# A change to a kernel

A Trainium2 kernel in Tile. Each change is traced through the code before it is run; then its result is given, and at the end why.

## The inputs

From the reference program:

~~~python
D_MODEL = 1024
BATCH = 1
SEQ = 256
DEPTH = 2
N_META = 16
N_MIXERS = 2
POOL_WINDOWS = (2, 4, 8, 16)
N_POOL_GROUPS = len(POOL_WINDOWS)
POOL_GROUP = D_MODEL // N_POOL_GROUPS
DIFF_HEAD_DIM = 64
DIFF_HEADS = D_MODEL // (2 * DIFF_HEAD_DIM)
D_FF = 256 * ((8 * D_MODEL // 3 + 255) // 256)
Q_BLOCK = 128
EPS = 1e-6
N_POOL_LAYERS = (DEPTH + 1) // 2
N_ATTN_LAYERS = DEPTH // 2
kernel_name = 'hybrid_pool_diffattn_macaron'
_drawn_inputs = setup_inputs
def setup_inputs(seed: int = 0) -> dict:
    key = jax.random.key(seed)
    ks = jax.random.split(key, 20)
    f32 = jnp.float32
    nrm = lambda k, s, sc: jax.random.normal(k, s, f32) * sc
    gain = lambda k, s: 1.0 + 0.02 * jax.random.normal(k, s, f32)
    NP, NA = N_POOL_LAYERS, N_ATTN_LAYERS
    return {
        'x': jax.random.normal(ks[0], (BATCH, SEQ, D_MODEL), f32),
        'meta_tokens': nrm(ks[1], (N_META, D_MODEL), 1.0),
        'ffn_norm_pre': gain(ks[2], (DEPTH, 2, D_MODEL)),
        'ffn_norm_post': gain(ks[3], (DEPTH, 2, D_MODEL)),
        'ffn_w1': nrm(ks[4], (DEPTH, 2, D_MODEL, D_FF), D_MODEL ** -0.5),
        'ffn_w3': nrm(ks[5], (DEPTH, 2, D_MODEL, D_FF), D_MODEL ** -0.5),
        'ffn_w2': nrm(ks[6], (DEPTH, 2, D_FF, D_MODEL), D_FF ** -0.5),
        'mix_norm_pre': gain(ks[7], (DEPTH, D_MODEL)),
        'mix_norm_post': gain(ks[8], (DEPTH, D_MODEL)),
        'pool_w': nrm(ks[9], (NP, N_POOL_GROUPS, POOL_GROUP, POOL_GROUP), POOL_GROUP ** -0.5),
        'pool_b': nrm(ks[10], (NP, N_POOL_GROUPS, POOL_GROUP), 0.01),
        'pool_scale': 1.0 + 0.1 * jax.random.normal(ks[11], (NP, D_MODEL), f32),
        'attn_w_qkv': nrm(ks[12], (NA, D_MODEL, 3 * D_MODEL), D_MODEL ** -0.5),
        'attn_w_o': nrm(ks[13], (NA, D_MODEL, D_MODEL), D_MODEL ** -0.5),
        'attn_lambda_q1': nrm(ks[14], (NA, DIFF_HEAD_DIM), 0.1),
        'attn_lambda_k1': nrm(ks[15], (NA, DIFF_HEAD_DIM), 0.1),
        'attn_lambda_q2': nrm(ks[16], (NA, DIFF_HEAD_DIM), 0.1),
        'attn_lambda_k2': nrm(ks[17], (NA, DIFF_HEAD_DIM), 0.1),
        'attn_subln': gain(ks[18], (NA, 2 * DIFF_HEAD_DIM)),
    }
def setup_inputs(seed=0):
    import zlib
    import numpy as np
    out = dict(_drawn_inputs(seed))
    spreads = {}
    factors = {'ffn_norm_post': 3.119,
     'attn_lambda_q1': 200.0,
     'attn_subln': 200.0,
     'mix_norm_pre': 3.01,
     'mix_norm_post': 3.499}
    for name, (base, spread) in spreads.items():
        noise = np.random.default_rng([zlib.crc32(name.encode()), seed]).standard_normal(out[name].shape)
        drawn = base * np.exp(spread * noise) if base else spread * noise
        out[name] = __import__('jax').numpy.asarray(drawn.astype(out[name].dtype))
    for name, factor in factors.items():
        out[name] = (out[name] * factor).astype(out[name].dtype)
    return out
~~~

## The kernel

This version passes the check below. Parts that the changes do not touch are left out, as marked.

~~~python
import math
from contextlib import ExitStack
import concourse.bass as bass
import concourse.tile as tile
from concourse import mybir
from concourse._compat import with_exitstack
from concourse.masks import make_identity
F32 = mybir.dt.float32
F32R = mybir.dt.float32r
AF = mybir.ActivationFunctionType
ALU = mybir.AluOpType
ENG = mybir.EngineType
PSUM = bass.MemoryType.PSUM
P = 128
D = 1024
NK = D // P
NMETA = 16
SEQ = 256
L = NMETA + SEQ
FF = 2816
NB = FF // P
H = 8
HD = 64
EPS = 1e-6
WINDOWS = (2, 4, 8, 16)
NEG = -3.0e38
LAMBDA_INIT = 0.8 - 0.6 * math.exp(-0.3)
UNIT = 1024
W2_CUT = (8, 7, 7)
RAW_BUFS = 6
WT_BUFS = 8
# ... lines 32 to 38 stand in the diff
        self.raws, self.parts = {}, {}
        self.loaded = self.highs = self.done = self.used = 0
    def _load(self):
        u = self.loaded
        src, n = self.units[u][:2]
        self.raws[u] = self.raw_pool.tile([P, UNIT], F32, tag="raw", name="raw")
        self.nc.sync.dma_start(out=self.raws[u][:, :n], in_=src)
        self.loaded += 1
    def load_ahead(self):
        while self.loaded < min(len(self.units), self.done + RAW_BUFS):
            self._load()
    def _high(self):
        u = self.highs
        if u == len(self.units):
# ... lines 53 to 62 stand in the diff
            if u == len(self.units):
                return
# ... lines 65 to 78 stand in the diff
        self.used += 1
        return self.parts.pop(u)
    def refill(self, limit=1, held=0):
        self.split(max(0, min(limit, self.used - held + WT_BUFS - SLACK - self.done)))
@with_exitstack
def trunk(ctx, tc, ht, w13a, w13b, w2t, w2n, wqkva, wqkv, wo, wp, vec, lamv, mask, band, fix, gpost, out):
    nc = tc.nc
    ctx.enter_context(tc.manual_schedule(engines={ENG.PE, ENG.Activation, ENG.DVE, ENG.SP}))
    const = ctx.enter_context(tc.tile_pool(name="const", bufs=1))
    act = ctx.enter_context(tc.tile_pool(name="act", bufs=1))
    raw_pool = ctx.enter_context(tc.tile_pool(name="raw", bufs=RAW_BUFS))
# ... lines 90 to 101 stand in the diff
                units.append((w2t[i, j, :, at * P:(at + m) * P], m * P))
# ... lines 103 to 109 stand in the diff
    units.extend((wqkv[hh, c], 1024) for hh in range(H - 2) for c in range(3))
    units.extend((wo[j], 1024) for j in range(NK))
    units.extend((w13a[3, k], 768) for k in range(NK))
    for b in range(3, NB):
        units.extend(up_units(3, b))
        units.append((w2n[b - 3], 1024))
    units.extend((w2n[b], 1024) for b in range(NB - 3, NB))
    w = Weights(nc, raw_pool, wt, units)
    h = [act.tile([P, L], F32, name=f"h{j}", tag=f"h{j}") for j in range(NK)]
    vt = const.tile([P, C_ALL], F32, name="vt")
# ... lines 120 to 122 left out
    ones = const.tile([P, P], F32, name="ones")
# ... lines 124 to 128 left out
    zero_c = const.tile([P, 1], F32, name="zero_c")
    nc.gpsimd.memset(zero_c, 0.0)
    ident = const.tile([P, P], F32, name="ident")
    make_identity(nc, ident)
    dummy = const.tile([P, 1], F32, name="dummy")
    half = const.tile([P, 32], F32, name="half")
    pbs = const.tile([P, NK], F32, name="pbs")
# ... lines 136 to 142 stand in the diff
        nc.tensor.matmul(out_ap, lhsT=a[1], rhs=b[0], start=False, stop=False)
        nc.tensor.matmul(out_ap, lhsT=a[0], rhs=b[1], start=False, stop=stop)
    def wcol(parts, c, n=P):
# ... lines 146 to 171 stand in the diff
            n = self.n
            t = tmp.tile([P, L], F32, tag="rt", name="rt", bufs=3)
            nc.vector.tensor_tensor(t[:, :n], self.post.bt[j][:, :n], self.post.r[:, :n], ALU.mult)
# ... lines 175 to 181 stand in the diff
                a0, b0 = self.post.ab
                t = tmp.tile([P, L], F32, tag="rt", name="rt", bufs=3)
                nc.vector.tensor_tensor(t[:, :n], b0[:, :n], self.post.r[:, :n], ALU.mult)
                nc.vector.tensor_tensor(hi[:, :n], a0[:, :n], t[:, :n], ALU.add)
                self.product(0)
            nc.vector.tensor_tensor(hj, hj, self.t[:, :n], ALU.add)
            if j:
                nc.scalar.mul(out=hi[:, :n], in_=hj, mul=g)
            sq = tmp.tile([P, L], F32, tag="rsq", name="rsq", bufs=3)
            nc.scalar.activation(out=sq[:, :n], in_=hj, func=AF.Square)
# ... lines 192 to 201 stand in the diff
            n = self.n
            if j == 0:
                return
            acc = tmp.tile([P, L], F32, tag="acc", name="acc")
            prev = self.sq[0] if j == 1 else self.acc
            nc.vector.tensor_tensor(acc[:, :n], prev[:, :n], self.sq[j][:, :n], ALU.add)
            self.acc = acc
    class Start(Residual):
        def tile(self, j):
            hi = act.tile([P, L], F32R, tag=f"xhi{j}", name="xhi")
            lo = act.tile([P, L], F32R, tag=f"xlo{j}", name="xlo")
            g = vt[:, self.g + j:self.g + j + 1]
            nc.scalar.mul(out=hi, in_=h[j], mul=g)
            nc.vector.scalar_tensor_tensor(lo, h[j], g, hi.bitcast(F32), ALU.mult, ALU.subtract)
            sq = tmp.tile([P, L], F32, tag="rsq", name="rsq", bufs=3)
            nc.scalar.activation(out=sq, in_=h[j], func=AF.Square)
            self.sq[j] = sq
# ... lines 219 to 232 stand in the diff
            self.bt[j] = act.tile([P, L], F32, tag=f"bt{j}", name="bt")
            o, g = self.bt[j][:, :self.n], self.gains[:, j:j + 1]
            if bias is None:
                nc.scalar.mul(out=o, in_=y, mul=g)
            elif dve:
                nc.vector.tensor_scalar(o, y, g, bias, ALU.mult, ALU.add)
            else:
                nc.scalar.activation(out=o, in_=y, func=AF.Identity, scale=g, bias=bias)
        def squared(self, j, y, scale=1.0, bias=0.0):
            n = self.n
            sq = tmp.tile([P, L], F32, tag="sq", name="sq")
# ... lines 244 to 248 left out
            else:
                acc = tmp.tile([P, L], F32, tag="pacc", name="pacc")
# ... lines 251 to 258 left out
    class Gate:
        def __init__(self, n, r2, pool, per_block):
            self.n, self.r2, self.pool, self.per_block = n, r2, pool, per_block
            self.parts = {}
# ... lines 263 to 270 left out
        def product(self, b, s, u3):
            n, name = self.n, f"{b}" if self.per_block else ""
            bufs = 1 if self.per_block else 5
            nc.vector.tensor_tensor(s[:, :n], u3[:, :n], s[:, :n], ALU.mult)
            hi = self.pool.tile([P, n], F32R, tag="ghi" + name, name="ghi", bufs=bufs)
            lo = self.pool.tile([P, n], F32R, tag="glo" + name, name="glo", bufs=bufs)
            nc.scalar.copy(out=hi, in_=s[:, :n])
            self.parts[b] = (hi, lo)
            self.left = (lo, s, hi)
        def low(self):
# ... lines 281 to 289 stand in the diff
                left.append(self.left)
# ... lines 291 to 301 stand in the diff
                if k == NK - 1:
                    s2 = bank()
                parts = w.take()
                x = res.x[k]
                for o, (a, c) in enumerate(((0, 0), (1, 0), (0, 1))):
                    for q in range(6):
                        nc.tensor.matmul(us[q][:, :n], lhsT=parts[a][:, q * P:(q + 1) * P], rhs=x[c],
                                         start=k == 0 and o == 0, stop=k == NK - 1 and o == 2)
                    if k == NK - 1 and o == 1:
# ... lines 311 to 317 stand in the diff
            gate.group(us)
            for b in range(3, NB):
                u1, u3 = bank(), bank()
                for c, u in enumerate((u1, u3)):
                    parts = w.take()
                    for k in range(NK):
                        mm3(u[:, :n], wcol(parts, k * P), res.x[k], k == 0, k == NK - 1)
# ... lines 325 to 332 left out
            for j in range(NK):
                y = bank()
                b = 0
                for q, m in enumerate(W2_CUT):
                    parts = w.take()
# ... lines 338 to 343 left out
                if j < NK - 1:
                    post.scaled(j, y[:, :n])
                    if j == 0:
                        post.first()
            post.rms(bank, False)
            post.scaled(NK - 1, y[:, :n])
    def pool_mix(res, ps, post):
# ... lines 351 to 386 stand in the diff
                    nc.vector.scalar_tensor_tensor(zlo[:m], z[q][ti][:m], r2[:m, ti:ti + 1], zhi[:m].bitcast(F32),
                                                   ALU.mult, ALU.subtract)
# ... lines 389 to 411 stand in the diff
                if j == 0:
                    post.first()
            post.rms(bank, True)
            for j in range(5, NK):
                post.scaled(j, ys[j][:, :L], pbg[:, j:j + 1])
    def attention(res, ap, mask_t, nlam, lam, bank_of):
        lam_t, lp, ls = lam
        def bank():
            return bank_of[0]()
# ... lines 421 to 435 stand in the diff
            qf, kf = st[hh]["q"], st[hh]["k"]
            out_s = []
            for c in range(2):
                rows = slice(c * HD, (c + 1) * HD)
                b = bank()
                nc.tensor.matmul(b[:, 0:144], lhsT=qf[rows, :P], rhs=kf[rows, :144], start=True, stop=True)
                nc.tensor.matmul(b[:, 144:144 + L], lhsT=qf[rows, P:], rhs=kf[rows, :], start=True, stop=True)
                out_s.append(b)
            return out_s
# ... lines 445 to 453 stand in the diff
                nc.scalar.mul(out=vh[:m, c * P:(c + 1) * P], in_=b[:m, c * P:(c + 1) * P], mul=rc[:m, c:c + 1])
            st[hh]["vh"] = vh
        def softmax_max(hh, sb):
            mx = ap.tile([P, 4], F32, tag="mx", name="mx")
            es = []
            for c in range(2):
                for i, (s, m, n) in enumerate(((sb[c][:, 0:144], mask_t[:, 128:L], 144), (sb[c][:, 144:144 + L], mask_t, L))):
                    t = ap.tile([P, n], F32, tag=f"sc{c}{i}", name="sc")
                    nc.vector.tensor_tensor_reduce(out=t, in0=s, in1=m, scale=1.0, scalar=NEG, op0=ALU.add, op1=ALU.max,
                                                   accum_out=mx[:, 2 * c + i:2 * c + i + 1])
                    es.append(t)
            nc.vector.tensor_scalar(mx, mx, -(HD ** -0.5), None, ALU.mult)
            st[hh]["es"] = (es, mx)
        def softmax_exp(hh):
            es, mx = st[hh]["es"]
            sm = ap.tile([P, 4], F32, tag="sm", name="sm")
            for q in range(4):
                nc.scalar.activation(out=es[q], in_=es[q], func=AF.Exp, scale=HD ** -0.5, bias=mx[:, q:q + 1],
                                     accum_out=sm[:, q:q + 1])
            st[hh]["sm"] = sm
        def softmax_mix(hh):
            es, sm = st[hh]["es"][0], st[hh]["sm"]
            nc.vector.reciprocal(sm, sm)
            nc.vector.tensor_scalar(sm[:, 2:4], sm[:, 2:4], nlam, None, ALU.mult)
            at = []
            for i, n in ((0, 144), (1, L)):
                p0, p1 = es[i], es[2 + i]
                a = ap.tile([P, n], F32, tag=f"a{i}", name="a", bufs=3)
                nc.vector.tensor_scalar(p1, p1, sm[:, 2 + i:3 + i], None, ALU.mult)
                nc.vector.scalar_tensor_tensor(a, p0, sm[:, i:i + 1], p1, ALU.mult, ALU.add)
                at.append(a)
            st[hh]["a"] = at
        def atrans(hh):
            a0, a1 = st[hh]["a"]
            b1, b2 = bank(), bank()
            nc.tensor.transpose(b1[:, 0:P], a0[:, 16:144], ident)
            nc.tensor.transpose(b1[:, P:2 * P], a1[:, 16:144], ident)
            nc.tensor.transpose(b1[:, 2 * P:3 * P], a1[:, 144:272], ident)
            nc.tensor.transpose(b2[:16, 0:P], a0[:, 0:16], ident)
            nc.tensor.transpose(b2[:16, P:2 * P], a1[:, 0:16], ident)
            at = ap.tile([P, 3 * P], F32, tag="at", name="at")
            am = ap.tile([16, 2 * P], F32, tag="am", name="am")
            nc.scalar.copy(out=at, in_=b1[:, 0:3 * P])
            nc.scalar.copy(out=am, in_=b2[:16, 0:2 * P])
            st[hh]["at"] = (at, am)
        def mix(hh):
            vh = st[hh]["vh"]
            at, am = st[hh]["at"]
            o = bank()
            nc.tensor.matmul(o[:, 0:256], lhsT=vh[:, 0:P], rhs=at[:, 0:256], start=True, stop=False)
            nc.tensor.matmul(o[:, P:256], lhsT=vh[:, P:2 * P], rhs=at[:, 256:384], start=False, stop=False)
            nc.tensor.matmul(o[:, 0:256], lhsT=vh[:16, 2 * P:3 * P], rhs=am, start=False, stop=True)
            sq = ap.tile([P, SEQ], F32, tag="osq", name="osq")
            nc.scalar.activation(out=sq, in_=o[:, :SEQ], func=AF.Square)
            st[hh]["o"] = (o, sq)
        def norm(hh):
            n = SEQ
            o, sq = st[hh]["o"]
            s = bank()
            nc.tensor.matmul(s[:, :n], lhsT=ones_e, rhs=sq, start=True, stop=True)
            y = ap.tile([P, SEQ], F32, tag="oy", name="oy")
            nc.scalar.activation(out=y, in_=s[:, :n], func=AF.Ln, scale=-2.0, bias=eps_c)
            nc.scalar.activation(out=y, in_=y, func=AF.Exp, scale=-0.5)
            st[hh]["n"] = (s, y)
        def scale_o(hh):
# ... lines 519 to 553 stand in the diff
        nc.scalar.activation(out=ls, in_=ls, func=AF.Exp)
        nc.vector.tensor_tensor(nlam, ls[:, 1:2], ls[:, 0:1], ALU.subtract)
        nc.vector.tensor_scalar(nlam, nlam, -LAMBDA_INIT, None, ALU.add)
        for hh in range(2):
            evac_q(hh, us[3 * hh])
# ... lines 559 to 595 stand in the diff
        bank_of[0] = lambda: pu.tile([P, 512], F32, tag="u", name="u")
        n = SEQ
        ys, parts = [], []
        for j in range(4):
            ys.append(py.tile([P, 512], F32, tag="y", name="y"))
            parts.append(w.take())
        def heads(j, lo, hi):
# ... lines 603 to 620 left out
        w.refill(2, held=4)
        for j in range(NK):
            if j >= 4:
                ys.append(py.tile([P, 512], F32, tag="y", name="y"))
# ... lines 625 to 635 left out
    def last_ffn(res, fp, pu, py):
        n = SEQ
        def ubank():
            return pu.tile([P, 512], F32, tag="u", name="u")
        def ybank():
            return py.tile([P, 512], F32, tag="y", name="y")
        gp = fp.tile([P, D], F32, name="gp")
        nc.sync.dma_start(out=gp, in_=gpost)
        nc.gpsimd.tensor_scalar(gp, gp, 0.5, None, ALU.mult)
        us = [ubank() for _ in range(4)] + [ybank() for _ in range(2)]
        for k in range(NK):
            res.tile(k)
            if k == NK - 1:
                s2 = ybank()
            parts = w.take()
            x = xcol(res.x[k], 0, n)
            for o, (a, c) in enumerate(((0, 0), (1, 0), (0, 1))):
                for q in range(6):
                    nc.tensor.matmul(us[q][:, :n], lhsT=parts[a][:, q * P:(q + 1) * P], rhs=x[c],
                                     start=k == 0 and o == 0, stop=k == NK - 1 and o == 2)
                if k == NK - 1 and o == 1:
                    nc.tensor.matmul(s2[:, :n], lhsT=ones, rhs=res.acc[:, :n], start=True, stop=True)
                    for t in range(2):
                        nc.tensor.matmul(s2[:, 300 + t:301 + t], lhsT=res.acc[:, t * P:(t + 1) * P], rhs=ones[:, 0:1],
# ... lines 660 to 666 stand in the diff
        gate.group(us)
        gs = gate.parts
        ys = [[ybank(), ybank()] for _ in range(2)]
        hn = [fp.tile([P, D], F32, name=f"hn{t}", tag=f"hn{t}") for t in range(2)]
        def down(b):
            parts = w.take()
# ... lines 673 to 676 left out
        for b in range(3, NB):
            u1, u3 = ubank(), ubank()
            for c, u in enumerate((u1, u3)):
                parts = w.take()
# ... lines 681 to 685 left out
                else:
                    gate.product(b, s, u3)
                    w.refill(1)
                    gate.low()
            down(b - 3)
            w.refill(1)
            if b in (8, 10, 12, 14):
# ... lines 693 to 699 stand in the diff
        for t in range(2):
            ms = fp.tile([P, 2], F32, tag="ms", name="ms", bufs=2)
            yg = fp.tile([P, D], F32, tag="yg", name="yg", bufs=2)
            junk = fp.tile([P, 512], F32, tag="junk", name="junk", bufs=2)
            o = fp.tile([P, D], F32, tag="o", name="o", bufs=2)
# ... lines 705 to 717 left out
            nc.vector.tensor_tensor(r, r, q, ALU.mult)
            for d in range(2):
                c = slice(d * 512, (d + 1) * 512)
                nc.vector.scalar_tensor_tensor(o[:, c], yg[:, c], r, hn[t][:, c], ALU.mult, ALU.add)
                nc.sync.dma_start(out=out[t, :, c], in_=o[:, c])
    w.load_ahead()
# ... lines 724 to 748 stand in the diff
        nc.sync.dma_start(out=lam_t, in_=lamv)
        lp = ap.tile([P, 2, HD], F32, name="lp", bufs=1)
        ls = ap.tile([P, 2], F32, name="ls", bufs=1)
# ... lines 752 to 761 stand in the diff
            attn_lambda_k2, attn_subln):
    import numpy as np
# ... lines 764 to 770 stand in the diff
    r["w13a"] = c(both[:, :, :, :3]).reshape(4, NK, P, 6 * P)
    r["w13b"] = c(both[:, :, :, 3:].transpose(0, 3, 4, 2, 1, 5)).reshape(4, NB - 3, 2, P, NK * P)
    w2 = np.asarray(ffn_w2)
    r["w2t"] = c(w2.reshape(4, NB, P, NK, P)[:3].transpose(0, 3, 2, 1, 4)).reshape(3, NK, P, NB * P)
    r["w2n"] = c(w2.reshape(4, NB, P, D)[3])
    qkv = np.asarray(attn_w_qkv)[0].reshape(NK, P, 3, H, P)
    r["wqkva"] = c(qkv[:, :, :, :2].transpose(0, 1, 3, 2, 4)).reshape(NK, P, 6 * P)
    r["wqkv"] = c(qkv[:, :, :, 2:].transpose(3, 2, 1, 0, 4)).reshape(H - 2, 3, P, NK * P)
    r["wo"] = c(np.asarray(attn_w_o)[0].reshape(H, P, NK, P).transpose(2, 1, 0, 3)).reshape(NK, P, H * P)
    r["wp"] = c(np.asarray(pool_w)[0].reshape(2, 2, 2, P, 256).transpose(0, 3, 1, 2, 4)).reshape(2, P, 1024)
    r["vec"] = c(np.concatenate([cols(a) for a in (ffn_norm_pre, ffn_norm_post, mix_norm_pre, mix_norm_post, pool_b,
                                                   pool_scale, attn_subln)], axis=1))
    lam = np.concatenate([np.asarray(a) for a in (attn_lambda_q1, attn_lambda_k1, attn_lambda_q2, attn_lambda_k2)], axis=0)
    r["lamv"] = c(np.broadcast_to(lam[None], (P, 4, HD)))
# ... lines 785 to 799 stand in the diff
    import numpy as _np
    import concourse.bacc as _bacc
    import concourse.tile as _tile
    from concourse.bass_utils import run_bass_kernel_spmd as _run
# ... lines 804 to 806 left out
    for name, a in laid.items():
        arrays[f"in_{name}"] = a
        args.append(nc.dram_tensor(f"in_{name}", a.shape, mybir.dt.from_np(a.dtype), kind="ExternalInput").ap())
    args.append(nc.dram_tensor("out_0", (2, P, D), F32, kind="ExternalOutput").ap())
# ... lines 811 to 815 left out
~~~

## The check

Each version is built for the chip and then run in the instruction-level simulator with its race detector on. The run must end, and the outputs must be finite and agree with the reference within bounds. A version can fail by a data race, a semaphore race, a deadlock, NaN or inf, wrong values, a read of memory that it has not written, or a refusal by the build. The simulator fills memory that was never written with NaN and refuses most reads of bytes that still belong to an earlier tile. Tile gives a tile its slot at its first write; tiles of one tag take their slots in the order in which the code first writes them, while other ready work may be reordered; a deadlock over slots is found when the kernel is built. The race detector takes semaphore waits and drains, with what follows from them, as order. Queue order serves between TensorE's matmuls and transposes, except in the row-tile case below; on another engine it does not order a compute instruction's write after an earlier compute instruction's read, whatever the distance. It also counts as data races, when nothing orders them, two engines on one PSUM bank and 32-partition quadrant, reads included; two matmuls from different row tiles of one tiling mode into one bank and quadrant; and two Pool instructions in which different Q7 cores both read or both write the same 16 partitions, the cores being counted from each operand's start partition. A wait on an engine's compute instruction covers its earlier compute instructions. Most reads of SBUF or PSUM bytes last written under another tensor's name are refused, padding included.

## Change 1, to the kernel above

~~~diff
--- before.py
+++ after.py
@@ -32,7 +32,6 @@
 SLACK = 1
 C_FPRE, C_FPOST, C_MPRE, C_MPOST, C_PB, C_PS, C_SUB = 0, 32, 64, 80, 96, 104, 112
 C_ALL = 113
-BAND = 512
 class Weights:
     def __init__(self, nc, raw_pool, pool, units):
         self.nc, self.raw_pool, self.pool, self.units = nc, raw_pool, pool, units
@@ -53,10 +52,13 @@
             return
         self.load_ahead()
         n = self.units[u][1]
+        self.highs += 1
+        if len(self.units[u]) > 2:
+            self.nc.scalar.copy(out=self.units[u][2], in_=self.raws[u][:, :n])
+            return
         hi = self.pool.tile([P, UNIT], F32R, tag="whi", name="whi", bufs=WT_BUFS + 1)
         self.nc.scalar.copy(out=hi[:, :n], in_=self.raws[u][:, :n])
         self.parts[u] = [hi, None]
-        self.highs += 1
     def split(self, count=1):
         for _ in range(count):
             u = self.done
@@ -65,14 +67,17 @@
             while self.highs <= min(u + 1, len(self.units) - 1):
                 self._high()
             raw, n = self.raws.pop(u), self.units[u][1]
-            if len(self.units[u]) == 2:
-                lo = self.pool.tile([P, UNIT], F32R, tag="wlo", name="wlo")
-                hi = self.parts[u][0]
-                self.nc.vector.tensor_tensor(lo[:, :n], raw[:, :n], hi[:, :n].bitcast(F32), ALU.subtract)
-                self.parts[u][1] = lo
             self.done += 1
+            if len(self.units[u]) > 2:
+                continue
+            lo = self.pool.tile([P, UNIT], F32R, tag="wlo", name="wlo")
+            hi = self.parts[u][0]
+            self.nc.vector.tensor_tensor(lo[:, :n], raw[:, :n], hi[:, :n].bitcast(F32), ALU.subtract)
+            self.parts[u][1] = lo
             self.load_ahead()
     def take(self):
+        while len(self.units[self.used]) > 2:
+            self.used += 1
         u = self.used
         while self.done <= u:
             self.split()
@@ -90,12 +95,16 @@
     wt = ctx.enter_context(tc.tile_pool(name="wt", bufs=WT_BUFS))
     tmp = ctx.enter_context(tc.tile_pool(name="tmp", bufs=2))
     units = []
+    early = ExitStack()
+    bands = early.enter_context(tc.tile_pool(name="bands", bufs=1, side="right")).tile([P, 4, 672], F32R, name="bands")
     def up_units(i, b):
         return [(w13b[i, b - 3, c], 1024) for c in range(2)]
     def ffn_units(i):
         units.extend((w13a[i, k], 768) for k in range(NK))
         for b in range(3, NB):
             units.extend(up_units(i, b))
+            if i == 0 and b % 4 == 0 and b < 20:
+                units.append((band[:, b // 4 - 1], 672, bands[:, b // 4 - 1]))
         for j in range(NK):
             at = 0
             for m in W2_CUT:
@@ -103,7 +112,6 @@
                 at += m
     ffn_units(0)
     units.extend((wp[u], 1024) for u in range(2))
-    units.extend((band[u], 1024, True) for u in range(2))
     ffn_units(1)
     ffn_units(2)
     units.extend((wqkva[k], 768) for k in range(NK))
@@ -136,7 +144,7 @@
     psg = const.tile([P, NK], F32, name="psg")
     subg = const.tile([P, 1], F32, name="subg")
     pbg = const.tile([P, NK], F32, name="pbg")
-    fix_t = const.tile([NMETA, 4, NMETA], F32, name="fix_t")
+    fix_t = const.tile([P, 4, NMETA], F32, name="fix_t")
     nc.gpsimd.dma_start(out=fix_t, in_=fix)
     def mm3(out_ap, a, b, start, stop):
         nc.tensor.matmul(out_ap, lhsT=a[0], rhs=b[0], start=start, stop=False)
@@ -146,26 +154,25 @@
         return parts[0][:, c:c + n], parts[1][:, c:c + n]
     def xcol(x, lo, hi):
         return x[0][:, lo:hi], x[1][:, lo:hi]
-    def newton(y, s, n, off, tag, shape):
-        t = tmp.tile(shape, F32, tag=f"nt{tag}", name="nt", bufs=1)
-        r = tmp.tile(shape, F32, tag=f"n{tag}", name="nr", bufs=1)
-        nc.vector.tensor_tensor(t[:, :n], y, y, ALU.mult)
-        nc.vector.scalar_tensor_tensor(t[:, :n], s, off, t[:, :n], ALU.add, ALU.mult)
-        nc.vector.scalar_tensor_tensor(r[:, :n], t[:, :n], 1.5, y, ALU.add, ALU.mult)
-        return r
-    def rsqrt(s, n, eps, tag, shape=(P, L)):
-        shape = list(shape)
-        y = tmp.tile(shape, F32, tag=f"ny{tag}", name="ny", bufs=1)
+    def newton(y, s, n, off):
+        t = tmp.tile([P, L], F32, tag="nt", name="nt", bufs=1)[:, :n]
+        nc.vector.tensor_tensor(t, y, y, ALU.mult)
+        nc.vector.scalar_tensor_tensor(t, s, off, t, ALU.add, ALU.mult)
+        nc.vector.scalar_tensor_tensor(y, t, 1.5, y, ALU.add, ALU.mult)
+    def rsqrt(s, n, eps, tag, width=L, ahead=None):
+        y = tmp.tile([P, width], F32, tag=f"ny{tag}", name="ny", bufs=1)
         nc.scalar.activation(out=y[:, :n], in_=s, func=AF.Abs_reciprocal_sqrt, scale=-2.0,
                              bias=eps_c if eps else zero_c)
-        return newton(y[:, :n], s, n, -0.5 * EPS if eps else 0.0, tag, shape)
+        if ahead is not None:
+            table(ahead, y[:, 0:1])
+        newton(y[:, :n], s, n, -0.5 * EPS if eps else 0.0)
+        return y
     def table(func, src):
         nc.scalar.activation(out=dummy, in_=src, func=func)
     class Residual:
-        def __init__(self, post, gcol, row=True):
-            self.row = row
-            self.post, self.lo, self.g = post, post.lo if post else 0, gcol
-            self.n = L - self.lo
+        def __init__(self, post, gcol):
+            self.post, self.g = post, gcol
+            self.n = post.n if post else L
             self.sq = [None] * NK
             self.x = [None] * NK
         def product(self, j):
@@ -175,7 +182,7 @@
             self.t = t
         def tile(self, j):
             n, g = self.n, vt[:, self.g + j:self.g + j + 1]
-            hj = h[j][:, self.lo:]
+            hj = h[j][:, :n]
             hi = act.tile([P, L], F32R, tag=f"xhi{j}", name="xhi")
             lo = act.tile([P, L], F32R, tag=f"xlo{j}", name="xlo")
             if j == 0:
@@ -192,10 +199,10 @@
             self.sq[j] = sq
             if j < NK - 1:
                 self.product(j + 1)
-            if j and self.row:
+            if j:
                 self.square(j - 1)
             nc.vector.scalar_tensor_tensor(lo[:, :n], hj, g, hi[:, :n].bitcast(F32), ALU.mult, ALU.subtract)
-            if j == NK - 1 and self.row:
+            if j == NK - 1:
                 self.square(j)
             self.x[j] = (hi, lo)
         def square(self, j):
@@ -219,14 +226,14 @@
             self.x[j] = (hi, lo)
             self.square(j)
     class Post:
-        def __init__(self, n, gains, next_gain, lo_tok, acc=None):
-            self.n, self.gains, self.next, self.lo, self.acc = n, gains, next_gain, lo_tok, acc
+        def __init__(self, n, gains, next_gain, acc=None):
+            self.n, self.gains, self.next, self.acc = n, gains, next_gain, acc
             self.bt = [None] * NK
         def first(self):
             n = self.n
             a0 = tmp.tile([P, L], F32, tag="a0", name="a0", bufs=1)
             b0 = tmp.tile([P, L], F32, tag="b0", name="b0", bufs=1)
-            nc.scalar.mul(out=a0[:, :n], in_=h[0][:, self.lo:], mul=vt[:, self.next:self.next + 1])
+            nc.scalar.mul(out=a0[:, :n], in_=h[0][:, :n], mul=vt[:, self.next:self.next + 1])
             nc.scalar.mul(out=b0[:, :n], in_=self.bt[0][:, :n], mul=vt[:, self.next:self.next + 1])
             self.ab = (a0, b0)
         def scaled(self, j, y, bias=None, dve=False):
@@ -281,9 +288,7 @@
             lo, s, hi = self.left
             nc.vector.tensor_tensor(lo, s[:, :self.n], hi.bitcast(F32), ALU.subtract)
         def group(self, us):
-            table(AF.Silu, self.r2[:, 0:1])
             ss = [self.silu(self.scale(us[2 * b])) for b in range(3)]
-            w.refill(1)
             left = []
             for b in range(3):
                 self.product(b, ss[b], us[2 * b + 1])
@@ -291,11 +296,12 @@
             w.refill(1)
             for self.left in left:
                 self.low()
+            w.refill(1)
     def ffn(i, res, ps, post):
         n = L
         def bank():
             return ps.tile([P, 512], F32, tag="bank", name="bank")
-        with tc.tile_pool(name=f"ffn{i}", bufs=1) as gp:
+        with tc.tile_pool(name=f"ffn{i}", bufs=1, reuse_waits="tile") as gp:
             us = [bank() for _ in range(6)]
             for k in range(NK):
                 res.tile(k)
@@ -311,7 +317,7 @@
                         nc.tensor.matmul(s2[:, :n], lhsT=ones, rhs=res.acc, start=True, stop=True)
                 if k >= 4:
                     w.refill(1)
-            r2 = rsqrt(s2[:, :n], n, True, "r2")
+            r2 = rsqrt(s2[:, :n], n, True, "r2", ahead=AF.Silu)
             post.acc = tmp.tile([P, L], F32, tag="pacc", name="pacc")
             nc.vector.tensor_scalar(post.acc, s2[:, :n], -0.5 * EPS, -2.0 * EPS * D / P, ALU.add, ALU.mult)
             gate = Gate(n, r2, gp, True)
@@ -351,36 +357,29 @@
         def bank():
             return ps.tile([P, 512], F32, tag="bank", name="bank")
         tok = ((0, P), (P, 2 * P), (2 * P, L))
-        z = [[bank() for _ in tok] for _ in range(2)]
-        sums = bank()[:, 0:3 * NK].rearrange("p (t j) -> p t j", t=3)
-        nc.vector.memset(sums, 0.0)
+        rows = (P, P, NMETA)
+        z = [[bank() for _ in rows] for _ in range(2)]
         for j in range(NK):
             res.tile(j)
-            if j == 0:
-                parts = [w.take(), None]
-            if j == 4:
-                parts[1] = w.take()
+            if j % 4 == 0:
+                parts = w.take()
             if j % 2:
                 g = j // 2
-                for ti, (lo, hi) in enumerate(tok):
+                for ti, m in enumerate(rows):
                     for kc in range(2):
-                        x = xcol(res.x[2 * g + kc], lo, hi)
-                        mm3(z[g // 2][ti][:hi - lo, (g % 2) * 256:(g % 2 + 1) * 256], x,
-                            wcol(parts[g // 2], ((g % 2) * 2 + kc) * 256, 256), kc == 0, kc == 1)
-                for jj in (j - 1, j):
-                    sq = res.sq[jj]
-                    for ti, (lo, hi) in enumerate(tok):
-                        nc.tensor.matmul(sums[:hi - lo, ti, jj:jj + 1], lhsT=sq[:, lo:hi], rhs=ones[:, 0:1],
-                                         start=True, stop=True)
-        ms = tmp.tile([P, 3], F32, tag="ms", name="ms", bufs=1)
-        nc.vector.tensor_reduce(ms, sums, mybir.AxisListType.X, ALU.add)
-        r2 = rsqrt(ms, 3, True, "rc", (P, 3))
-        with tc.tile_pool(name="poolw", bufs=1) as pw:
+                        x = xcol(res.x[2 * g + kc], *tok[ti])
+                        mm3(z[g // 2][ti][:m, (g % 2) * 256:(g % 2 + 1) * 256], x,
+                            wcol(parts, ((g % 2) * 2 + kc) * 256, 256), kc == 0, kc == 1)
+        sums = bank()[:, 0:3]
+        nc.vector.memset(sums, 0.0)
+        for ti, m in enumerate(rows):
+            nc.tensor.matmul(sums[:m, ti:ti + 1], lhsT=res.acc[:, tok[ti][0]:tok[ti][1]], rhs=ones[:, 0:1], start=True, stop=True)
+        r2 = rsqrt(sums, 3, True, "rc", 3)
+        with tc.tile_pool(name="poolw", bufs=1, reuse_waits="tile") as pw:
             zs = []
             for q in range(2):
                 row = []
-                for ti, (lo, hi) in enumerate(tok):
-                    m = hi - lo
+                for ti, m in enumerate(rows):
                     zhi = pw.tile([P, 512], F32R, tag=f"zhi{q}{ti}", name="zhi")
                     zlo = pw.tile([P, 512], F32R, tag=f"zlo{q}{ti}", name="zlo")
                     nc.scalar.mul(out=zhi[:m], in_=z[q][ti][:m], mul=r2[:m, ti:ti + 1])
@@ -389,23 +388,17 @@
                     row.append((zhi, zlo))
                 zs.append(row)
             ys = []
-            bands = [w.take()[0] for _ in range(2)]
             for j in range(NK):
                 y = bank()
                 ys.append(y)
                 g = j // 2
                 c = (j % 4) * P
-                for ti, (lo, hi) in enumerate(tok):
-                    m = hi - lo
-                    first = 0 if ti < 2 else 16
-                    at = (g % 2) * BAND + (240 - ti * P if ti < 2 else 0)
+                for ti, m in enumerate(rows):
+                    at, n = ((P, L), (0, SEQ), (400, L))[ti]
                     for part in range(2):
-                        nc.tensor.matmul(y[:, first:L], lhsT=zs[j // 4][ti][part][:m, c:c + P],
-                                         rhs=bands[g // 2][:m, at:at + L - first],
-                                         start=ti == 0 and part == 0, stop=False)
-                for part in range(2):
-                    nc.tensor.matmul(y[:, :NMETA], lhsT=zs[j // 4][0][part][:NMETA, c:c + P].bitcast(F32),
-                                     rhs=fix_t[:, g, :], start=False, stop=part == 1)
+                        nc.tensor.matmul(y[:, :n], lhsT=zs[j // 4][ti][part][:m, c:c + P], rhs=bands[:m, g, at:at + n],
+                                         start=ti == 0 and part == 0, stop=ti == 2 and part == 1)
+                nc.vector.tensor_tensor(y[:, SEQ:L], y[:, SEQ:L], fix_t[:, g, :], ALU.mult)
                 post.squared(j, y[:, :L], vt[:, C_PS + j:C_PS + j + 1], pbs[:, j:j + 1])
                 if j < 5:
                     post.scaled(j, y[:, :L], pbg[:, j:j + 1], dve=j > 0)
@@ -421,15 +414,16 @@
         o_parts = [None] * H
         st = {}
         def evac_q(hh, q):
-            qf = ap.tile([P, SEQ], F32, tag="qf", name="qf")
-            nc.vector.tensor_tensor(qf, q[:, :SEQ], st["r2"][:, NMETA:L], ALU.mult)
+            qf = ap.tile([P, SEQ], F32, tag="qf", name="qf", bufs=3)
+            nc.vector.tensor_tensor(qf, q[:, :SEQ], st["r2"][:, :SEQ], ALU.mult)
             st[hh] = {"q": qf}
         def evac_k(hh, k):
-            kf = ap.tile([P, L], F32, tag="kf", name="kf")
-            nc.vector.tensor_tensor(kf, k[:, :L], st["r2"][:, :L], ALU.mult)
+            kf = ap.tile([P, L], F32, tag="kf", name="kf", bufs=3)
+            nc.vector.tensor_tensor(kf[:, NMETA:], k[:, :SEQ], st["r2"][:, :SEQ], ALU.mult)
+            nc.vector.tensor_tensor(kf[:, :NMETA], k[:, SEQ:L], st["r2"][:, SEQ:L], ALU.mult)
             st[hh]["k"] = kf
         def evac_v(hh, v):
-            vf = ap.tile([P, L], F32, tag="vf", name="vf")
+            vf = ap.tile([P, L], F32, tag="vf", name="vf", bufs=3)
             nc.scalar.copy(out=vf, in_=v[:, :L])
             st[hh]["v"] = vf
         def scores(hh):
@@ -445,9 +439,9 @@
         def vtrans(hh):
             vf = st[hh]["v"]
             b = bank()
-            nc.tensor.transpose(b[:, 0:P], vf[:, 16:144], ident)
-            nc.tensor.transpose(b[:, P:2 * P], vf[:, 144:272], ident)
-            nc.tensor.transpose(b[:16, 2 * P:3 * P], vf[:, 0:16], ident)
+            nc.tensor.transpose(b[:, 0:P], vf[:, 0:P], ident)
+            nc.tensor.transpose(b[:, P:2 * P], vf[:, P:2 * P], ident)
+            nc.tensor.transpose(b[:16, 2 * P:3 * P], vf[:, 2 * P:L], ident)
             vh = ap.tile([P, 3 * P], F32, tag="vh", name="vh", bufs=3)
             rc = st["rc"]
             for c, m in ((0, P), (1, P), (2, 16)):
@@ -519,35 +513,36 @@
             n = SEQ
             o = st[hh]["o"][0]
             s, y = st[hh]["n"]
-            r = newton(y, s[:, :n], n, -0.5 * EPS, "ro", [P, L])
+            newton(y, s[:, :n], n, -0.5 * EPS)
             of = ap.tile([P, SEQ], F32, tag="of", name="of")
-            nc.vector.scalar_tensor_tensor(of, o[:, :SEQ], subg, r[:, :n], ALU.mult, ALU.mult)
+            nc.vector.scalar_tensor_tensor(of, o[:, :SEQ], subg, y, ALU.mult, ALU.mult)
             hi = ap.tile([P, SEQ], F32R, tag=f"ohi{hh}", name="ohi", bufs=1)
             lo = ap.tile([P, SEQ], F32R, tag=f"olo{hh}", name="olo", bufs=1)
             nc.scalar.copy(out=hi, in_=of)
             nc.vector.tensor_tensor(lo, of, hi.bitcast(F32), ALU.subtract)
             o_parts[hh] = (hi, lo)
         us = [bank() for _ in range(6)]
-        spans = [(NMETA, L), (0, L), (0, L)] * 2
+        spans = [SEQ, L, L] * 2
         for k in range(NK):
             res.tile(k)
             if k == NK - 1:
                 s2 = bank()
+                nc.vector.memset(s2[:, 300:303], 0.0)
             parts = w.take()
             x = res.x[k]
             for o, (a, c) in enumerate(((0, 0), (1, 0), (0, 1))):
-                for q, (lo, hi) in enumerate(spans):
-                    nc.tensor.matmul(us[q][:, :hi - lo], lhsT=parts[a][:, q * P:(q + 1) * P], rhs=x[c][:, lo:hi],
+                for q, n in enumerate(spans):
+                    nc.tensor.matmul(us[q][:, :n], lhsT=parts[a][:, q * P:(q + 1) * P], rhs=x[c][:, :n],
                                      start=k == 0 and o == 0, stop=k == NK - 1 and o == 2)
                 if k == NK - 1 and o == 1:
                     nc.tensor.matmul(s2[:, :L], lhsT=ones, rhs=res.acc, start=True, stop=True)
-                    for ti, lo in enumerate((16, 144, 0)):
-                        nc.tensor.matmul(s2[:, 300 + ti:301 + ti], lhsT=res.acc[:, lo:lo + P], rhs=ones[:, 0:1],
+                    for ti, m in enumerate((P, P, NMETA)):
+                        nc.tensor.matmul(s2[:m, 300 + ti:301 + ti], lhsT=res.acc[:, ti * P:ti * P + m], rhs=ones[:, 0:1],
                                          start=True, stop=True)
             if k >= 4:
                 w.refill(1)
         st["r2"] = rsqrt(s2[:, :L], L, True, "r2")
-        st["rc"] = rsqrt(s2[:, 300:303], 3, True, "rc", (P, 3))
+        st["rc"] = rsqrt(s2[:, 300:303], 3, True, "rc", 3)
         nc.scalar.preload_act_table_set("natural_log_exp_and_others")
         nc.vector.tensor_tensor(lp, lam_t[:, 0::2, :], lam_t[:, 1::2, :], ALU.mult)
         nc.vector.tensor_reduce(ls, lp, mybir.AxisListType.X, ALU.add)
@@ -559,37 +554,56 @@
             evac_k(hh, us[3 * hh + 1])
             evac_v(hh, us[3 * hh + 2])
         def project(c):
-            lo = NMETA if c == 0 else 0
+            n = SEQ if c == 0 else L
             b = bank()
             parts = w.take()
             for k in range(NK):
-                mm3(b[:, :L - lo], wcol(parts, k * P), xcol(res.x[k], lo, L), k == 0, k == NK - 1)
+                mm3(b[:, :n], wcol(parts, k * P), xcol(res.x[k], 0, n), k == 0, k == NK - 1)
             return b
-        q2 = project(0)
-        for hh in range(2):
-            softmax_max(hh, scores(hh))
-            vtrans(hh)
-            softmax_exp(hh)
-            if hh == 0:
-                w.refill(1)
-        for hh in range(2):
-            softmax_mix(hh)
-        for hh in range(2, H):
-            evac_q(hh, q2 if hh == 2 else project(0))
-            w.refill(2)
+        evac_q(2, project(0))
+        evac_k(2, project(1))
+        sb = scores(0)
+        vtrans(0)
+        softmax_max(0, sb)
+        softmax_exp(0)
+        sb = scores(1)
+        vtrans(1)
+        w.refill(1)
+        softmax_max(1, sb)
+        softmax_exp(1)
+        evac_v(2, project(2))
+        softmax_mix(0)
+        w.refill(1)
+        softmax_mix(1)
+        sb = scores(2)
+        vtrans(2)
+        softmax_max(2, sb)
+        w.refill(1)
+        softmax_exp(2)
+        late = []
+        for hh in range(3, H):
+            evac_q(hh, project(0))
+            if hh == 3:
+                softmax_mix(2)
+            w.refill(1)
             evac_k(hh, project(1))
             w.refill(1)
-            atrans(hh - 2)
+            atrans(hh - 3)
             evac_v(hh, project(2))
-            mix(hh - 2)
+            mix(hh - 3)
+            if hh == H - 1:
+                atrans(hh - 2)
             sb = scores(hh)
             vtrans(hh)
             softmax_max(hh, sb)
-            norm(hh - 2)
+            norm(hh - 3)
             softmax_exp(hh)
-            scale_o(hh - 2)
+            scale_o(hh - 3)
             w.refill(1)
             softmax_mix(hh)
+        mix(5)
+        norm(5)
+        scale_o(5)
         return o_parts, (atrans, mix, norm, scale_o)
     def attn_out(o_parts, steps, pu, py, post, bank_of):
         atrans, mix, norm, scale_o = steps
@@ -660,7 +674,7 @@
                                          start=True, stop=True)
             if k >= 4:
                 w.refill(1)
-        r2 = rsqrt(s2[:, :n], n, True, "r2")
+        r2 = rsqrt(s2[:, :n], n, True, "r2", ahead=AF.Silu)
         epsb = fp.tile([P, 2], F32, name="epsb")
         nc.vector.tensor_scalar(epsb, s2[:, 300:302], -0.5 * EPS, -2.0 * EPS, ALU.add, ALU.mult)
         gate = Gate(n, r2, fp, False)
@@ -693,7 +707,7 @@
                 t, d = divmod((b - 8) // 2, 2)
                 tr = ubank()
                 for q in range(4):
-                    nc.tensor.transpose(tr[:, q * P:(q + 1) * P], h[4 * d + q][:, NMETA + t * P:NMETA + (t + 1) * P], ident)
+                    nc.tensor.transpose(tr[:, q * P:(q + 1) * P], h[4 * d + q][:, t * P:(t + 1) * P], ident)
                 nc.scalar.copy(out=hn[t][:, d * 512:(d + 1) * 512], in_=tr)
         table(AF.Abs_reciprocal_sqrt, gate.s[:, 0:1])
         last = [(w.take(), gs.pop(b)) for b in range(NB - 3, NB)]
@@ -724,25 +738,26 @@
     nc.vector.tensor_scalar(half, vt[:, C_FPOST:C_FPOST + 32], 0.5, None, ALU.mult)
     mp0, mp1 = C_MPOST, C_MPOST + NK
     with tc.tile_pool(name="ps", bufs=8, space=PSUM) as ps:
-        post = Post(L, half[:, 0:8], C_MPRE, 0)
+        post = Post(L, half[:, 0:8], C_MPRE)
         ffn(0, Start(None, C_FPRE), ps, post)
         nc.vector.tensor_tensor(pbs, vt[:, C_PB:C_PB + NK], vt[:, C_PS:C_PS + NK], ALU.mult)
         nc.vector.tensor_tensor(psg, vt[:, C_PS:C_PS + NK], vt[:, mp0:mp1], ALU.mult)
         nc.vector.tensor_tensor(pbg, pbs, vt[:, mp0:mp1], ALU.mult)
         nc.vector.tensor_scalar(subg, vt[:, C_SUB:C_SUB + 1], 1.0 - LAMBDA_INIT, None, ALU.mult)
-        res = Residual(post, C_MPRE, row=False)
-        post = Post(L, psg, C_FPRE + 8, 0)
+        res = Residual(post, C_MPRE)
+        post = Post(L, psg, C_FPRE + 8)
         pool_mix(res, ps, post)
+        early.close()
         res = Residual(post, C_FPRE + 8)
-        post = Post(L, half[:, 8:16], C_FPRE + 16, 0)
+        post = Post(L, half[:, 8:16], C_FPRE + 16)
         ffn(1, res, ps, post)
         res = Residual(post, C_FPRE + 16)
-        post = Post(L, half[:, 16:24], C_MPRE + 8, 0)
+        post = Post(L, half[:, 16:24], C_MPRE + 8)
         ffn(2, res, ps, post)
         res = Residual(post, C_MPRE + 8)
-        post = Post(SEQ, vt[:, mp1:mp1 + NK], C_FPRE + 24, NMETA)
+        post = Post(SEQ, vt[:, mp1:mp1 + NK], C_FPRE + 24)
         late = ExitStack()
-        ap = late.enter_context(tc.tile_pool(name="attn", bufs=2))
+        ap = late.enter_context(tc.tile_pool(name="attn", bufs=2, reuse_waits="tile"))
         mask_t = ap.tile([P, L], F32, name="mask_t", bufs=1)
         nc.sync.dma_start(out=mask_t, in_=mask)
         lam_t = ap.tile([P, 4, HD], F32, name="lam_t", bufs=1)
@@ -752,10 +767,11 @@
         nlam = ap.tile([P, 1], F32, name="nlam", bufs=1)
         bank_of = [lambda: ps.tile([P, 512], F32, tag="bank", name="bank")]
         o_parts, steps = attention(res, ap, mask_t, nlam, (lam_t, lp, ls), bank_of)
-    with tc.tile_pool(name="pu", bufs=4, space=PSUM) as pu, tc.tile_pool(name="py", bufs=4, space=PSUM) as py:
+    with tc.tile_pool(name="pu", bufs=4, space=PSUM, reuse_waits="tile") as pu, \
+            tc.tile_pool(name="py", bufs=4, space=PSUM, reuse_waits="tile") as py:
         attn_out(o_parts, steps, pu, py, post, bank_of)
         late.close()
-        with tc.tile_pool(name="ffn3", bufs=1) as fp:
+        with tc.tile_pool(name="ffn3", bufs=1, reuse_waits="tile") as fp:
             last_ffn(Residual(post, C_FPRE + 24), fp, pu, py)
 def _layout(x, meta_tokens, ffn_norm_pre, ffn_norm_post, ffn_w1, ffn_w3, ffn_w2, mix_norm_pre, mix_norm_post,
             pool_w, pool_b, pool_scale, attn_w_qkv, attn_w_o, attn_lambda_q1, attn_lambda_k1, attn_lambda_q2,
@@ -764,7 +780,7 @@
     c = np.ascontiguousarray
     def cols(a):
         return np.asarray(a).reshape(-1, P).T
-    h0 = np.concatenate([np.asarray(meta_tokens), np.asarray(x)[0]], axis=0)
+    h0 = np.concatenate([np.asarray(x)[0], np.asarray(meta_tokens)], axis=0)
     r = {"ht": c(h0.T.reshape(NK, P, L).transpose(1, 0, 2))}
     both = np.stack([np.asarray(ffn_w1), np.asarray(ffn_w3)], axis=2)
     both = both.reshape(4, 2, NK, P, NB, P).transpose(0, 2, 3, 4, 1, 5)
@@ -785,15 +801,17 @@
     q = np.arange(P)[:, None]
     key = np.arange(L)[None, :]
     r["mask"] = np.where(key <= q + 144, 0.0, NEG).astype(np.float32)
-    d = np.arange(BAND)[None, None, :] - 240 - np.arange(P)[None, :, None]
-    win = np.array(WINDOWS)[:, None, None]
-    bd = np.where((d >= 0) & (d < win), 1.0 / win, 0.0) - (d == 0)
-    r["band"] = c(bd.astype(np.float32).reshape(2, 2, P, BAND).transpose(0, 2, 1, 3)).reshape(2, P, 2 * BAND)
     t = np.arange(NMETA)
     win = np.array(WINDOWS)[None, :, None]
+    d = np.arange(400)[None, None, :] - P - np.arange(P)[:, None, None]
+    toeplitz = np.where((d >= 0) & (d < win), 1.0 / win, 0.0) - (d == 0)
     cnt = np.minimum(t[None, None, :] + 1, win)
-    d = t[None, None, :] - t[:, None, None]
-    r["fix"] = c(np.where((d >= 0) & (d < win), 1.0 / cnt - 1.0 / win, 0.0).astype(np.float32))
+    d = np.concatenate([np.arange(NMETA, L), t])[None, None, :] - t[:, None, None]
+    width = np.minimum(t + 1, win[0, :, :])[None].transpose(2, 1, 0)
+    ends = np.zeros((P, 4, L))
+    ends[:NMETA] = np.where((d >= 0) & (d < win), 1.0 / win, 0.0) - np.where(d == 0, width / win, 0.0)
+    r["band"] = c(np.concatenate([toeplitz, ends], axis=2).astype(np.float32))
+    r["fix"] = c(np.broadcast_to((win / cnt).astype(np.float32), (P, 4, NMETA)))
     r["gpost"] = c(np.broadcast_to(np.asarray(ffn_norm_post)[1, 1][None], (P, D)))
     return r
 def kernel(**inputs):
~~~

### Trace

1. The diff, hunk by hunk.
 - `BAND` goes. `_high` copies a three-entry unit straight into its third entry. `split` counts it and continues, and `take` skips it.
 - A pool `bands` (side right) holds [128,4,672] F32R. Four band units go into FFN 0's stream, and the two old ones go.
 - `fix_t` becomes [128,4,16].
 - `newton` works in place with one tag `nt`. `rsqrt` gains `ahead` and returns `y`.
 - `Residual` and `Post` lose `lo` and `row`, and tokens sit in columns 0..255 with meta in 256..271.
 - `group` moves a refill and loses its `table` call. Pools gain `reuse_waits="tile"`.
 - `pool_mix` has new `sums`, a new band product, and a DVE multiply in PSUM.
 - Attention has new evacuations, a memset of `s2[:, 300:303]`, three-deep `qf/kf/vf` and a longer software pipeline.
 - Final transposes, Post arguments and host layout follow the token order.

2. Does the weight stream stay consistent? Band units come at b=4, 8, 12, 16, giving indices 0..3. At `split` with u a band unit, `_high` has already read `raws[u]` on ScalarE. `raws.pop(u)` and `done += 1` follow, and `continue` skips `load_ahead`. The next `_high` begins with `self.load_ahead()`, so the unit it needs (done+1, inside done+6) is loaded. For a normal unit `done` rises before the subtract, but `load_ahead` still follows it, so the slot's last reader is emitted first. `take` steps over the band unit and pops the next `parts`; every band unit lies below a later taken unit, so all four copies precede `pool_mix`.

3. Can the whi slots run out? `refill` bounds done-used at 7, one hi runs ahead (8), and there are 9 slots. A band unit takes no slot, so the real number is lower. In `attn_out` the refill keeps `held=4`.

4. Space. The full total cannot be formed, because Gate's tiles are left out; the change can be. Old [P,L] norm tags: nt, n, ny for r2, plus nt and n for ro, plus three more if `rms` has its own tag. New: nt, ny r2, ny rms. That frees 8·1088−3·1088=5440 bytes. `bands` is 4·672·4=10752. FFN 0 beside it needs 44·1088=47872, together 58624.
 Old attention pool: about 53120, on a base larger by 5440, so 58560 plus roughly 96 bytes of small tags, i.e. 58656. The new FFN 0 peak is no higher than the one that fitted. New attention is 53120+1024+2176=56320, lower still. If `rms` shares a tag, only 3264 is freed and the new peak is about 2.2 KB above the old one. Those lines are left out, so a small risk stays.

5. In-place `newton`. t=y², t=(s+off)t, y=(t+1.5)y, with s=-0.5·mean: the same formula as before. `table(ahead, y[:, 0:1])` reads column 0 on ScalarE before VectorE rewrites it. This is a cross-engine write after read on one tile; Tile tracks such pairs and emits the wait. `scale_o` calls `newton(y, s[:, :n], ...)` with `y` [P,256] and uses `y` afterwards, so the `None` return is harmless. Each VectorE op has at most one PSUM input.

6. Pool row sums. `square` now always runs. `rsq` has 3 slots: sq[2] is written while sq[0], sq[1] await `square(1)`, which is exactly three. `sums` is the 7th bank after six z banks. VectorE zeroes 3 columns, then three matmuls write rows :128, :128, :16. Each `start=True` clears only bits, and the Trainium skill's page "PSUM — Partial Sum Buffer" says data outside the output stays. Rows 16..127 of column 2 are 0, so the reciprocal root of eps is finite.

7. The band product, by numbers.
 - ti=0 uses band columns 128..399: d = outcol − row. Meta outcols 256..271 give d ≥ 129, zero.
 - ti=1 uses 0..255: d = outcol −128 − row, correct for tokens 128..255.
 - ti=2 uses 400..671: d = 16+c−t for tokens and t'−t for meta.
 
 Meta diagonal: (1/win − width/win) times win/cnt gives 1/cnt − 1, since width equals cnt there. Off-diagonals give 1/cnt. Token columns have full windows, position 16 included. Shapes: toeplitz (128,4,400), ends (128,4,272), `width` (16,4,1). All values are multiples of 1/16, so the rounded copy is exact.

8. Written bytes. ti=0 covers y[:, :272], its first matmul with start; ti=1 adds to 256 columns, ti=2 to 272. VectorE's multiply is ordered between PE and `squared`, all on one tile. `fix_t` now has 128 partitions, matching y, and the host array is broadcast to 128.

9. Token order in attention. `kf[:, 16:]` takes tokens and `kf[:, :16]` takes meta, so mask and scores keep the original key order. `vtrans` puts tokens in 0:256 and meta in 256:272 of the same layout `mix` reads. `rc` columns follow the spans 0:128, 128:256, 256:272. `nc.vector.memset(s2[:, 300:303], 0.0)` comes before the matmuls into s2, so rows 16..127 of column 302 are defined. Q spans are 256 wide and `evac_q` reads 256 of r2.

10. Slot rotation under manual order, a likely place for deadlock.
 - `qf/kf/vf`, 3: head 3 reuses head 0's, and `scores(0)`, `vtrans(0)` were emitted. Head 7 reuses 4's.
 - `sc*`, 2: `softmax_max(2)` follows `softmax_mix(0)`; `softmax_max(3)` follows `softmax_mix(1)`; `softmax_max(4)` follows `softmax_mix(2)`.
 - `a`, 3: `softmax_mix(3)` follows `atrans(0)`. At hh=7, `atrans(4)` and `atrans(5)` precede `softmax_mix(7)`.
 - `vh`, 3: `vtrans(3)` follows `mix(0)`; `vtrans(7)` follows `mix(4)`.
 - `at`, 2: `atrans(5)` is written after `mix(4)`, and `mix(5)` reads it later; two live at most.
 - Banks at hh=7: o, two of atrans, two of scores, one of vtrans, one of norm: 7 of 8, most already evacuated.
 
 Every reuse has its last reader earlier in program order, and no cycle appears.

11. Heads leaving the function: 0..4 in the loop and 5 after it, so 6 and 7 remain for `attn_out`, as before. Its loop body is left out.

12. After attention `Post(SEQ, ...)` gives n=256, `h[j][:, :n]` is the tokens, and the transposes read `t*P`. `Post.first` reads `h[0][:, :n]`. The host puts x before meta.

13. `reuse_waits="tile"` and `side="right"` concern how Tile places pools and waits at reuse. Tile generates the waits from tile accesses. `early.close()` comes after the last read of `bands`, and `poolw` is already closed.

14. Weighing. No printed line leads to a failure. The riskiest new accesses are the `bands` copies from the weight stream, closed by `take` skipping past units already split, and `s2[16:, 302]`, closed by the memset. The remaining doubt is space in FFN 0 and the pool options. The forecast is a pass.

Verdict before the run: it passes the check (chance of passing: 84 in 100).

### Result

The version passed the check.

## Why change 1 passed

A near version deadlocked:

~~~text
DeadlockException: Deadlock detected!
Tile raw_8019 (needed by I-8020, InstDMACopy from kernel.py::44) is waiting for a slot of tag 'raw' (without tag= or offset=, a tile's tag is its name) of pool 'raw' (bufs=6); all of that tag's slots are held by raw_7582, raw_7619, raw_7842, raw_7877, raw_7912, raw_7953.
Tile qf_8012 (needed by I-8013, InstTensorTensor from kernel.py::418) is waiting for a slot of tag 'qf' (without tag= or offset=, a tile's tag is its name) of pool 'attn' (bufs=2); all of that tag's slots are held by qf_7973, qf_7980.
If the tiles on a line above must be live at the same time, raise bufs= for their tag or give some of them another tag.
[cut]
~~~

From that version to this one:

~~~diff
--- before.py
+++ after.py
@@ -415,14 +415,14 @@
         st = {}
         def evac_q(hh, q):
-            qf = ap.tile([P, SEQ], F32, tag="qf", name="qf")
+            qf = ap.tile([P, SEQ], F32, tag="qf", name="qf", bufs=3)
             nc.vector.tensor_tensor(qf, q[:, :SEQ], st["r2"][:, :SEQ], ALU.mult)
             st[hh] = {"q": qf}
         def evac_k(hh, k):
-            kf = ap.tile([P, L], F32, tag="kf", name="kf")
+            kf = ap.tile([P, L], F32, tag="kf", name="kf", bufs=3)
             nc.vector.tensor_tensor(kf[:, NMETA:], k[:, :SEQ], st["r2"][:, :SEQ], ALU.mult)
             nc.vector.tensor_tensor(kf[:, :NMETA], k[:, SEQ:L], st["r2"][:, SEQ:L], ALU.mult)
             st[hh]["k"] = kf
         def evac_v(hh, v):
-            vf = ap.tile([P, L], F32, tag="vf", name="vf")
+            vf = ap.tile([P, L], F32, tag="vf", name="vf", bufs=3)
             nc.scalar.copy(out=vf, in_=v[:, :L])
             st[hh]["v"] = vf
~~~

The riskiest place is the new order `evac_q(2, project(0))`, `evac_k(2, project(1))`, then `sb = scores(0)`. Heads 0 and 1 are evacuated before it and no `scores` call has run, so three `qf` and three `kf` tiles are live. `bufs=3` on both tags gives each a slot. The first reuse is head 3, written after `scores(0)`.

With pool default `bufs=2`, the message shows `qf_8012` waiting while `qf_7973` and `qf_7980` hold both slots. These are likely heads 2, 0 and 1. Head 0's slot frees only after `scores(0)`, which stands later in the order that `tc.manual_schedule` fixes. The VectorE queue stops at the `evac_q(2)` multiply, and the `ALU.subtract` of later weight units stands behind it. `raw_8019` therefore waits with all six `raw` slots held. The PE side of the cycle is in the cut part; likely `scores(0)` stands behind `project(1)`.

`kf` likewise has three tiles first written before `scores(0)`; two slots for it alone were not run. `vf` would likely manage with two, since `vtrans(0)` precedes `evac_v(2)` (not run). The kernel before the change called `scores(hh)` for heads 0 and 1 before `evac_q(2)`, so two slots sufficed.

The deciding rule, that a tile's first write needs a slot of its tag that no earlier tile still holds, comes from the message and the check's slot rules.

The trace in hindsight. The forecast was right. One detail of step 9 is wrong: 256:272 is the slice of `vf` that `vtrans` reads for meta, while the result lands in `vh[:16, 2 * P:3 * P]`, columns 256 to 383, which is what `mix` reads; its conclusion stands. Step 10 decided it: "head 3 reuses head 0's, and `scores(0)`, `vtrans(0)` were emitted" holds with three slots. It never says that `evac_q(2)` and then `project(1)` come before `scores(0)`, which is why two `qf` slots fail. Recounted: step 4's 58624, 56320 and 5440 bytes agree, as do the three `rsq` slots of step 6 and the band columns of step 7. Steps 4 and 11 rest partly on left-out lines (`rms`, the loop in `attn_out`), and step 13 guesses at `reuse_waits` and `side`. The pass settles the space doubt and shows that these options build and run in the simulator; it says nothing of the chip.

To carry over. When a manually scheduled pipeline is deepened, count for each tag the tiles first written before the oldest one's last reader is emitted, prologue included, and compare that with `bufs`.
